# A change to a kernel

A Trainium2 kernel in Tile for eight cores. Each change is traced through the code before it is run; then its result is given, and at the end why.

## The inputs

From the reference program:

~~~python
D_MODEL = 1024
BATCH = 1
SEQ = 256
DEPTH = 2
GRID_W = 64
CTX_LEN = 256
N_EVEN = (DEPTH + 1) // 2
N_ODD = DEPTH // 2
N_MOD = 9
DEEPNORM_ALPHA = (2.0 * DEPTH) ** 0.25
DEEPNORM_BETA = (8.0 * DEPTH) ** -0.25
LN_EPS = 1e-5
RMS_EPS = 1e-6
MACARON_WEIGHT = 0.5
FFN_HIDDEN = ((8 * D_MODEL // 3 + 255) // 256) * 256
HYENA_WIDTH = D_MODEL // 2
HYENA_ORDER = 2
HYENA_FILTERS = HYENA_ORDER - 1
HYENA_PROJ = (HYENA_ORDER + 1) * HYENA_WIDTH
HYENA_BANDS = 16
HYENA_EMB = 1 + 2 * HYENA_BANDS
HYENA_FILTER_HIDDEN = 64
HYENA_FAST_DECAY = 0.3
HYENA_SLOW_DECAY = 1.5
HYENA_TARGET = 1e-2
GLA_WIDTH = D_MODEL - HYENA_WIDTH
GLA_HEADS = 4
GLA_DV = GLA_WIDTH // GLA_HEADS
GLA_DK = GLA_DV // 2
GLA_QK = GLA_HEADS * GLA_DK
GLA_RANK = 16
GLA_TAU = 16.0
GLA_CHUNK = 64
EVEN_SIZES = (HYENA_PROJ, GLA_QK, GLA_QK, GLA_WIDTH, GLA_WIDTH, GLA_RANK, GLA_RANK)
EVEN_IN = HYENA_PROJ + 2 * GLA_QK + 2 * GLA_WIDTH + 2 * GLA_RANK
ATTN_HEAD_DIM = 128
ATTN_KV_HEADS = 2
~~~

The reference program's inputs, by name, type and shape, before any split over the cores:

~~~text
x: bfloat16 [1, 256, 1024]
c: bfloat16 [1, 1024]
ctx: bfloat16 [1, 256, 1024]
c_ctx: bfloat16 [1024]
ada_w: bfloat16 [2, 1024, 9216]
ada_b: bfloat16 [2, 9216]
ln_g: bfloat16 [2, 3, 1024]
ln_b: bfloat16 [2, 3, 1024]
ffn_w1: bfloat16 [2, 2, 1024, 5632]
ffn_w2: bfloat16 [2, 2, 2816, 1024]
even_w_in: bfloat16 [1, 1024, 3104]
even_w_out: bfloat16 [1, 1024, 1024]
hyena_conv_w: bfloat16 [1, 3, 1536]
hyena_conv_b: bfloat16 [1, 1536]
hyena_f_w1: bfloat16 [1, 33, 64]
hyena_f_b1: bfloat16 [1, 64]
hyena_f_fr1: bfloat16 [1, 64]
hyena_f_w2: bfloat16 [1, 64, 64]
hyena_f_b2: bfloat16 [1, 64]
hyena_f_fr2: bfloat16 [1, 64]
hyena_f_w3: bfloat16 [1, 64, 1024]
hyena_f_b3: bfloat16 [1, 1024]
hyena_skip: bfloat16 [1, 1, 512]
gla_gate_up: bfloat16 [1, 2, 16, 256]
gla_gate_b: bfloat16 [1, 2, 256]
gla_norm_g: bfloat16 [1, 128]
attn_w_in: bfloat16 [1, 1024, 1536]
attn_w_out: bfloat16 [1, 1024, 1024]
attn_q_norm: bfloat16 [1, 128]
attn_k_norm: bfloat16 [1, 128]
~~~

## The kernel

This version passes the check below. Parts that the changes do not touch are left out, as marked.

~~~python
import math
import ml_dtypes
import numpy as np
import concourse.bass as bass
from concourse import mybir
ACT = mybir.ActivationFunctionType
ALU = mybir.AluOpType
AX = mybir.AxisListType
BF = mybir.dt.bfloat16
F32 = mybir.dt.float32
I32 = mybir.dt.int32
U16 = mybir.dt.uint16
G8 = [list(range(8))]
ALPHA = (2.0 * 2) ** 0.25
LN_EPS = 1e-5
RMS_EPS = 1e-6
FF = 2816
HF = 352
SZ = (128, 128, 96)
TWO_PI = 2.0 * math.pi
MAGIC = 12582912.0
RSQRT_SEED = float(0x5F3759DF)
def input_shard_spec():
    c8 = ("core_a", "core_b", "hbm")
    return {
        "ffn_w2": (None, None, c8, None),
        "attn_w_out": (None, c8, None),
    }
def _consts():
    f = np.float32
    L = 256
# ... lines 32 to 52 left out
    sb = (tp < tk).astype(f)
# ... lines 54 to 58 left out
    col = np.tile(np.arange(64, dtype=f), 4)
# ... lines 60 to 81 left out
def kernel(tc, ins, outs):
    nc = tc.nc
    out = outs[0]
    C = {k: nc.inline_tensor(v, name="kc_" + k) for k, v in _consts().items()}
# ... lines 86 to 90 left out
    V, S, P, T = nc.vector, nc.scalar, nc.gpsimd, nc.tensor
    from contextlib import ExitStack
    with ExitStack() as es:
# ... lines 94 to 100 left out
        def sb(name, shape, dt=BF):
            return wp.tile(list(shape), dt, name=name)
        SINGLE = ("osq", "ors", "ln_xc", "ln_rs", "snd", "rcv", "aT", "ac", "h0", "h1", "sn_", "we", "wo", "ga_", "la", "ot", "rp_", "pe", "pn")
        def rt(tag, shape, dt=BF):
            return (r1 if tag.startswith(SINGLE) else rot).tile(list(shape), dt, name=tag)
        def gu():
            return ps_gu.tile([128, 512], F32, name="gu")
        def py():
            return ps_y.tile([128, 512], F32, name="py")
        def pu():
            return ps_u.tile([128, 512], F32, name="pu")
        def pm(dt=F32):
            return ps_m.tile([128, 512 if dt == F32 else 1024], dt, name="pm")
        class Model:
            t = 0.0
            acc = 0.0
            last = None
            trig = None
            mile = None
            a0 = None
        md = Model()
        def after_(inst, other):
            tc.add_manual_dep(
                inst.ins,
                other.ins.name,
                mybir.DependencyInfo(mybir.DependencyClass.Sync, mybir.DependencyReason.DATA),
                reason="pace",
            )
        def keep_warm(n, behind=None):
            p = py()
            for i in range(n):
                x = T.matmul(p[:, 0:256], ident[:, 128:256], ident[:], start=True, stop=True)
                if i == 0 and behind is not None:
                    after_(x, behind)
            md.last = x
            md.t += 0.12 * n
        def mm(out_, lhsT, rhs, start=True, stop=True):
            n = 1
            for d in rhs.shape[1:]:
                n *= d
            md.acc += max(n, 56) * (4.0 if lhsT.dtype == F32 else 1.0) / 2400.0 * 1.2
            md.last = T.matmul(out_, lhsT, rhs, start=start, stop=stop)
        def tp(out_, in_, idn):
            md.acc += 128 / 2400.0 * 1.2
            md.last = T.transpose(out_, in_, idn)
        def after(inst, other):
            tc.add_manual_dep(
                inst.ins,
                other.ins.name,
                mybir.DependencyInfo(mybir.DependencyClass.Sync, mybir.DependencyReason.DATA),
                reason="paced load",
            )
# ... lines 153 to 157 left out
        S.dma_start(out=crow[0:8, :], in_=ins["c"].rearrange("b (k p) -> (b k) p", p=128))
        S.dma_start(out=crow[8:16, :], in_=ins["c_ctx"].rearrange("(k p) -> k p", p=128))
        ident = sb("ident", [128, 256])
        ld(out=ident[:], in_=C["pi"][:, :])
        I = ident[:, 128:256]
        PERM = ident[:, 0:128]
        groups = [(0, 0, 2), (0, 2, 3), (0, 5, 4), (1, 0, 5), (1, 5, 4)]
        ada_sb, adab_sb = {}, {}
        def load_ada(gi):
            l, s0, n = groups[gi]
            w = rt("adaw", [128, 8, n * 128])
            ada_sb[gi] = w
            bt = sb(f"adab{gi}", [1, n * 128])
            adab_sb[gi] = bt
            def piece(k0, kn):
                return lambda: [ld(out=w[:, k0 : k0 + kn, :], in_=ins["ada_w"][l, k0 * 128 : (k0 + kn) * 128, bass.ds(pid * (n * 128) + s0 * 1024, n * 128)].rearrange("(k p) f -> p k f", p=128))]
            def bias():
                return [ld(out=bt[:], in_=ins["ada_b"][l : l + 1, bass.ds(pid * (n * 128) + s0 * 1024, n * 128)])]
            ps = [(0.397 * n, piece(0, 4)), (0.397 * n, piece(4, 4)), (0.05, bias)]
            return ps
        def now(pieces):
            r = []
            for _, f in pieces:
                r += f()
            return r
        now(load_ada(0))
        xin = {}
        for st, nm in ((1, "ctx"), (0, "x")):
# ... lines 186 to 188 left out
        def load_w1(l, j):
            w = rot.tile([128, 8, 704], BF, name="w1")
            W1[l, j] = w
            def piece(h, kh):
                return lambda: [
                    ld(
                        out=w[:, kh * 4 : kh * 4 + 4, h * HF : (h + 1) * HF],
                        in_=ins["ffn_w1"][l, j, kh * 512 : kh * 512 + 512, bass.ds(pid * HF + h * FF, HF)].rearrange("(k p) f -> p k f", p=128),
                    )
                ]
            return [(1.1, piece(h, kh)) for h in range(2) for kh in range(2)]
        def load_w2(l, j):
            w = rot.tile([128, 3, 1024], BF, name="w2")
            W2[l, j] = w
            return [
                (0.8, lambda: [ld(out=w[:, 0, :], in_=ins["ffn_w2"][l, j, 0:128, :])]),
                (0.8, lambda: [ld(out=w[:, 1, :], in_=ins["ffn_w2"][l, j, 128:256, :])]),
                (0.6, lambda: [ld(out=w[0:96, 2, :], in_=ins["ffn_w2"][l, j, 256:352, :])]),
            ]
# ... lines 208 to 222 left out
        dec = sb("dec", [128, 2, 64], F32)
        CS = sb("CS", [128, 2, 512])
        GT = sb("GT", [128, 2, 2, 256])
        we = rt("we", [128, 8, 544])
        HYC, QC, GC, LC, KC, VC = 0, 192, 256, 320, 352, 416
        GUw = sb("GUw", [128, 128])
        P.memset(GUw[:], 0.0)
        GL = sb("GL", [128, 516], F32)
        TF, TB, SF, SB_ = (GL[:, i * 128 : (i + 1) * 128] for i in range(4))
        EXF, EXB = GL[:, 512:514], GL[:, 514:516]
        MK = sb("MK", [128, 256], U16)
        wo = rt("wo", [128, 2, 1024])
        RP = sb("RP", [128, 2, 256])
        def lde(c0, n, expr):
            return lambda: [ld(out=we[:, :, c0 : c0 + n], in_=ins["even_w_in"][0, :, bass.ds(expr, n)].rearrange("(k p) f -> p k f", p=128))]
        def ld_f3(h):
            return lambda: [
                ld(out=fw3[0:64, h * 64 : h * 64 + 64], in_=ins["hyena_f_w3"][0, :, bass.ds(pid * 64 + h * 512, 64)]),
                ld(out=fw3[64:65, h * 64 : h * 64 + 64], in_=ins["hyena_f_b3"][:, bass.ds(pid * 64 + h * 512, 64)]),
            ]
        def ld_gu(b0, d):
            cc = slice(d * 64, d * 64 + 64)
            return lambda: [
                ld(out=GUw[b0 + 16 * d : b0 + 16 * d + 16, cc], in_=ins["gla_gate_up"][0, d, :, bass.ds(head * 64, 64)]),
                ld(out=GUw[b0 + 32 : b0 + 33, cc], in_=ins["gla_gate_b"][0, d : d + 1, bass.ds(head * 64, 64)]),
            ]
        def one(out_, in_):
            return lambda: [ld(out=out_, in_=in_)]
# ... lines 251 to 271 left out
        for st in (0, 1):
# ... lines 273 to 302 left out
        for st in (0, 1):
# ... lines 304 to 306 left out
        for st in (0, 1):
# ... lines 308 to 320 left out
        S.dma_start(out=fT[:], in_=C["featsT"][:, :])
        fw1b, fw2b = sb("fw1b", [33, 64]), sb("fw2b", [64, 64])
        S.dma_start(out=fw1b[:], in_=ins["hyena_f_w1"][0])
        S.dma_start(out=fw2b[:], in_=ins["hyena_f_w2"][0])
# ... lines 325 to 331 left out
        def exch(dst, src, stream, **kw):
            with ExitStack() as sx:
                if md.trig is not None:
                    sx.enter_context(tc.issue_after(md.trig))
                cc = sx.enter_context(tc.collective(replica_groups=G8, shared_outs=[dst], sems=1, stream=stream))
                (r,) = cc.sems
                n = cc.remote_dma_broadcast_einops(dst, src, remote_sem=r, **kw)
                md.trig = [i for i in nc.cur_bb.bb.instructions if "HostgenTrigger" in type(i).__name__][-1]
                cc.wait_inc(r, n, acquire=[dst])
        def allgather(dst, src, stream):
            exch(dst, src, stream, repeat="R p f -> S p R f")
        def alltoall(dst, src, stream):
            exch(dst, src, stream, rearrange="R p S f -> S p R f")
        warmed = sb("warmed", [128, 8, 1], F32)
        allgather(warmed[:], warm[:], "warm")
        MODS = {}
        def ada(gi):
            l, s0, n = groups[gi]
            w, bt = ada_sb[gi], adab_sb[gi]
            p = pm()
            own = sb(f"adao{gi}", [128, n * 2], F32)
            for i in range(n):
                o = p[:, 4 * i : 4 * i + 4]
                mm(o, bt[:, i * 128 : (i + 1) * 128], one2[:], start=True, stop=False)
                for k in range(8):
                    mm(o, w[:, k, i * 128 : (i + 1) * 128], scT[:, k].rearrange("p h s -> p (h s)"), start=False, stop=(k == 7))
            V.tensor_reduce(own[:].rearrange("p (i s) -> p i s", s=2), p[:, 0 : 4 * n].rearrange("p (i h s) -> p i s h", h=2, s=2), axis=AX.X, op=ALU.add)
            full = sb(f"adaf{gi}", [128, 8, n * 2], F32)
            allgather(full[:], own[:], "ada")
            v = full[:].rearrange("p r (i s) -> p (r i) s", s=2)
            for s in range(n):
                MODS[l, s0 + s] = v[:, s * 8 : s * 8 + 8, :]
            return own
# ... lines 365 to 369 left out
        a0, a0p = {}, {}
        for st in (1, 0):
# ... lines 372 to 379 left out
        for st in (1, 0):
# ... lines 381 to 387 left out
        def load_z():
            pz = pu()
            pzb = pz[:].bitcast(BF)[:, 0:512].rearrange("p (d t) -> p d t", d=8)
            for dt in range(8):
                tp(pzb[:, dt, :], xown[:, dt * 128 : (dt + 1) * 128], I[0:64, 0:64])
            for st in (0, 1):
                z[st] = rt(f"z{st}", [128, 8, 32], F32)
                S.copy(z[st][:], pzb[:, :, st * 32 : st * 32 + 32])
# ... lines 396 to 401 left out
        def load_parA():
            pa2 = pm(BF)
            tp(pa2[:, 0:32], rowA[:], I[0:32, 0:32])
            with tc.issue_after(md.a0.ins):
                V.tensor_copy(parA[:], pa2[:, 0:32])
        def load_parB():
            with tc.issue_after(md.a0.ins):
                V.tensor_copy(rowB[96:128, 64:128], rowB[96:128, 0:64])
            pb_ = pm(BF)
            tp(pb_[:, 0:128], rowB[:], I)
            V.tensor_copy(parB[:], pb_[:, 0:128])
        def lng(l, s):
            i = (l * 3 + s) * 8
            return parB[:, i : i + 8], parB[:, 48 + i : 56 + i]
        GATES, NEXT = {}, {}
        def prep_gate(l, s, f, E=V):
            g = sb(f"gate{l}{s}", [128, 8, 2], F32)
            E.tensor_scalar(g[:], MODS[l, 3 * s + 2], f, None, ALU.mult)
            GATES[l, s] = g
        def prep_next(l, s, l2, s2, E=V):
            g, b = lng(l, s)
            gb = g.unsqueeze(2).broadcast_to([128, 8, 2])
            bb = b.unsqueeze(2).broadcast_to([128, 8, 2])
            t = sb(f"nt{l}{s}", [128, 8, 2], F32)
            gp = sb(f"ng{l}{s}", [128, 8, 2], F32)
            bp = sb(f"nb{l}{s}", [128, 8, 2], F32)
            E.tensor_scalar(t[:], MODS[l2, 3 * s2 + 1], 1.0, None, ALU.add)
            E.tensor_tensor(out=gp[:], in0=t[:], in1=gb, op=ALU.mult)
            E.tensor_tensor(out=bp[:], in0=t[:], in1=bb, op=ALU.mult)
            E.tensor_tensor(out=bp[:], in0=bp[:], in1=MODS[l2, 3 * s2], op=ALU.add)
            NEXT[l, s] = (gp, bp)
# ... lines 433 to 438 left out
        def sine(dst, src, b, fr):
            u = rt("la", [64, 256], F32)
            w = rt("ga_a", [64, 256], F32)
            V.tensor_scalar(u[:], src, parA[0:64, b : b + 1], parA[0:64, fr : fr + 1], ALU.add, ALU.mult)
            V.tensor_scalar(w[:], u[:], 1.0 / TWO_PI, MAGIC, ALU.mult, ALU.add)
            V.tensor_scalar(w[:], w[:], -MAGIC, -TWO_PI, ALU.add, ALU.mult)
            V.tensor_tensor(w[:], w[:], u[:], ALU.add)
            V.tensor_scalar(w[:], w[:], math.pi * (1 - 1e-7), -math.pi * (1 - 1e-7), ALU.min, ALU.max)
            S.activation(dst, w[:], ACT.Sin)
        KH = {}
        invn = sb("invn", [128, 1], F32)
        def hyena_filter():
            p = pm()
            mm(p[0:64, 0:256], fw1[:], fT[:], start=True, stop=True)
            sine(hA[0:64, :], p[0:64, 0:256], 16, 17)
            yield 4.0
            p = pm()
            mm(p[0:64, 0:256], fw2[:], hA[0:64, :], start=True, stop=True)
            sine(hB[0:64, :], p[0:64, 0:256], 18, 19)
            yield 4.0
            p = pm()
            for c in range(2):
                mm(p[:, c * 128 : c * 128 + 128], hB[:, c * 128 : c * 128 + 128], fw3[:], start=True, stop=True)
            k = sb("kfb", [128, 2, 2, 64], F32)
            V.tensor_tensor(k[:], p[:, 0:256].rearrange("p (c d f) -> p c d f", c=2, d=2), dec[:].unsqueeze(2).broadcast_to([128, 2, 2, 64]), ALU.mult)
            V.memset(k[0:1, 0, 1, :], 0.0)
            kq = sb("kq", [128, 2, 2, 64], F32)
            S.activation(kq[:].rearrange("p a b c -> p (a b c)"), k[:].rearrange("p a b c -> p (a b c)"), ACT.Square)
            e = sb("ke", [128, 2, 64])
            o = sb("ko", [128, 2, 64])
            V.tensor_tensor(e[:], k[:, :, 0, :], k[:, :, 1, :], ALU.add)
            V.tensor_tensor(o[:], k[:, :, 0, :], k[:, :, 1, :], ALU.subtract)
            yield 2.0
            p = pm()
            for b0 in (0, 64):
                i = 0
                for c in range(2):
                    for d in range(2):
                        mm(p[b0 : b0 + 64, 0:1], kq[:, c, d, :], ones1[:], start=(i == 0), stop=(i == 3))
                        i += 1
            nrm = sb("nrm", [128, 1], F32)
            V.tensor_scalar(nrm[:], p[:, 0:1], 1e-6, None, ALU.add)
            rsqrt(invn[:], nrm[:], 1, "kn")
            p = pm()
            pv = p[:].rearrange("p (f r c) -> p f r c", f=2, r=2)
            for ft in range(2):
                for r, src in ((0, e), (1, o)):
                    for c in range(2):
                        mm(pv[:, ft, r, 0:64], CS[:, c, r * 256 + ft * 128 : r * 256 + ft * 128 + 128], src[:, c, :], start=(c == 0), stop=(c == 1))
            for r, nm in ((0, "KR"), (1, "KI")):
                kk = sb(nm, [128, 2, 2, 128], F32)
                KH[nm] = kk
                for ri in range(2):
                    src = pv[:, :, r, 0:64].unsqueeze(2).broadcast_to([128, 2, 2, 64])
                    dst = kk[:, :, ri, :].rearrange("p f (s c) -> p f s c", s=2)
                    if ri == 0:
                        S.copy(dst, src)
                    else:
                        V.tensor_copy(dst, src)
        def rsqrt(dst, v, n, tag):
            y = rt("rsy" + tag, [128, n], F32)
            t = rt("rst" + tag, [128, n], F32)
            V.tensor_scalar(y[:].bitcast(I32), v.bitcast(I32), -0.5, RSQRT_SEED, ALU.mult, ALU.add)
            for it in range(2):
                V.tensor_tensor(t[:], y[:], y[:], ALU.mult)
                V.scalar_tensor_tensor(t[:], t[:], -0.5, v, ALU.mult, ALU.mult)
                V.scalar_tensor_tensor(dst if it == 1 else y[:], t[:], 1.5, y[:], ALU.add, ALU.mult)
        def send_partial(st, gate, f, rcv):
            snd = rt(f"snd{st}", [128, 8, 8, 32])
            if st in zlater:
                zlater.pop(st)()
            for dp in range(4):
                p = py()
                for i in range(2):
                    f(p[:, i * 256 : (i + 1) * 256], dp * 2 + i)
                for i in range(2):
                    dt = dp * 2 + i
                    src = p[:, i * 256 : (i + 1) * 256].rearrange("p (s t) -> p s t", s=8)
                    if dp != 2:
                        S.activation(snd[:, :, dt, :], src, ACT.Copy, scale=gate[:, dt, st : st + 1])
                    else:
                        V.tensor_scalar(snd[:, :, dt, :], src, gate[:, dt, st : st + 1], None, ALU.mult)
                if dp < 3:
                    yield ("tail", 0.0)
            yield ("tail", 0.8)
            alltoall(rcv[:], snd[:].rearrange("p s d t -> p s (d t)"), f"a2a{st}")
            yield ("tail", 2.6)
        zlater = {}
        def ln_tail(st, rcv, l, s, aT, last=False):
            p = pu()
            for r in range(8):
                mm(p[:, 0:256], I, rcv[:, r, :], start=(r == 0), stop=(r == 7))
            u = rt("ln_u", [128, 8, 32], F32)
            V.scalar_tensor_tensor(u[:].rearrange("p d t -> p (d t)"), z[st][:].rearrange("p d t -> p (d t)"), ALPHA, p[:, 0:256], ALU.mult, ALU.add)
            uq = rt("ln_uq", [128, 8, 2, 32])
            V.tensor_copy(uq[:, :, 0, :], u[:])
            S.activation(uq[:, :, 1, :], u[:], ACT.Square)
            yield ("tail", 0.8)
            stt = p[:, 256:320]
            for dt in range(8):
                mm(stt, onesD[:], uq[:, dt].rearrange("p c t -> p (c t)"), start=(dt == 0), stop=(dt == 7))
            msq = rt("ln_m2", [128, 32], F32)
            S.activation(msq[:], stt[:, 0:32], ACT.Square)
            v = rt("ln_v", [128, 32], F32)
            V.scalar_tensor_tensor(v[:], stt[:, 32:64], LN_EPS, msq[:], ALU.add, ALU.subtract)
            xc = rt(f"ln_xc{st}", [128, 8, 32], F32)
            V.tensor_tensor(xc[:], u[:], stt[:, 0:32].unsqueeze(1).broadcast_to([128, 8, 32]), ALU.subtract)
            rstd = rt(f"ln_rs{st}", [128, 32], F32)
            g, b = lng(l, s)
            if not last:
                gp, bp = NEXT[l, s]
                xg = rt("ln_xg", [128, 8, 32], F32)
                V.tensor_tensor(xg[:], xc[:], gp[:, :, st].unsqueeze(2).broadcast_to([128, 8, 32]), ALU.mult)
            rsqrt(rstd[:], v[:], 32, "ln")
            rb = rstd[:].unsqueeze(1).broadcast_to([128, 8, 32])
            zn = rt(f"z{st}", [128, 8, 32], F32)
            if not last:
                t = rt("ln_t", [128, 8, 32], F32)
                V.tensor_tensor(t[:], xg[:], rb, ALU.mult)
                ao = rt("ln_ao", [128, 8, 32])
                md.mile = V.tensor_tensor(ao[:], t[:], bp[:, :, st].unsqueeze(2).broadcast_to([128, 8, 32]), ALU.add)
            n = rt("ln_n", [128, 8, 32], F32)
            def update_z():
                V.tensor_tensor(n[:], xc[:], rb, ALU.mult)
                V.tensor_tensor(n[:], n[:], g.unsqueeze(2).broadcast_to([128, 8, 32]), ALU.mult)
                V.tensor_tensor(zn[:], n[:], b.unsqueeze(2).broadcast_to([128, 8, 32]), ALU.add)
                z[st] = zn
            if last:
                update_z()
                return
            zlater[st] = update_z
            yield ("tail", 3.4)
            allgather(aT[:].rearrange("p r d t -> p r (d t)"), ao[:].rearrange("p d t -> p (d t)"), f"ag{st}")
            yield 2.9
        def ffn(st, l, j, rhs, gate):
            w1, w2 = W1[l, j], W2[l, j]
            h = rt(f"h{st}", [128, 3, 256])
            for t in range(3):
                n = SZ[t]
                p = gu()
                for e in range(2):
                    for k in range(8):
                        mm(p[0:n, e * 256 : e * 256 + 256], w1[:, k, e * HF + t * 128 : e * HF + t * 128 + n], rhs(k), start=(k == 0), stop=(k == 7))
                    if e == 0:
                        yield "mid"
                sg = rt("sg", [128, 256], F32)
                S.activation(sg[0:n, :], p[0:n, 0:256], ACT.Silu)
                V.tensor_tensor(h[0:n, t, :], sg[0:n, :], p[0:n, 256:512], ALU.mult)
                yield 0.0 if t < 2 else ("tail", 0.8)
            done(("silu", l, j, st), 0.0)
            def f(o, dt):
                for t in range(3):
                    n = SZ[t]
                    mm(o, w2[0:n, t, dt * 128 : (dt + 1) * 128], h[0:n, t, :], start=(t == 0), stop=(t == 2))
            rcv = rt(f"rcv{st}", [128, 8, 256])
            yield ("wait", ("gate", l, 0 if j == 0 else 2))
            yield from send_partial(st, GATES[l, 0 if j == 0 else 2], f, rcv)
            return rcv
        def new_aT(st):
            return rt(f"aT{st}", [128, 8, 8, 32])
        def rhs_of(aT):
            return lambda k: aT[:, :, k, :]
        def tok_contig(aT):
            ac = rt("ac", [128, 8, 256])
            V.tensor_copy(ac[:, 0:4].rearrange("p d (r t) -> p d r t", r=8), aT[:, :, 0:4, :].rearrange("p r d t -> p d r t"))
            V.tensor_copy(ac[:, 4:8].rearrange("p d (r t) -> p d r t", r=8), aT[:, :, 4:8, :].rearrange("p r d t -> p d r t"))
            return ac
        HG = {st: sb(f"HG{st}", [128, 256]) for st in (0, 1)}
        def hrow(st):
            return slice(0, 64) if st == 0 else slice(64, 128)
        def grow(st):
            return slice(64, 128) if st == 0 else slice(0, 64)
        sil = sb("sil", [128, 256], F32)
        qin, kin, vsb, exx, dS = {}, {}, {}, {}, {}
        def gla_a(st, aT, filler=None):
            rhs = rhs_of(aT)
            r = grow(st)
            lo_r = slice(64, 96) if st == 1 else slice(0, 32)
            lo_k = slice(64, 97) if st == 1 else slice(0, 33)
            p = gu()
            if st == 1:
                for k in range(8):
                    mm(p[0:96, 0:256], we[:, k, GC : GC + 96], rhs(k), start=(k == 0), stop=(k == 7))
            else:
                for k in range(8):
                    mm(p[0:32, 0:256], we[:, k, LC : LC + 32], rhs(k), start=(k == 0), stop=(k == 7))
                    mm(p[64:128, 0:256], we[:, k, GC : GC + 64], rhs(k), start=(k == 0), stop=(k == 7))
            V.tensor_copy(lo_sb[st][lo_r, :], p[lo_r, 0:256])
            gg = rt("ga_g", [128, 256], F32)
            S.copy(gg[r, :], p[r, 0:256])
            yield ("lock", 0.0)
            pqk = gu()
            for k in range(8):
                mm(pqk[0:64, 0:256], we[:, k, QC : QC + 64], rhs(k), start=(k == 0), stop=(k == 7))
                mm(pqk[64:128, 0:256], we[:, k, QC : QC + 64], rhs(k), start=(k == 0), stop=(k == 7))
            yield ("lock", 0.0)
            px = pm()
            for c in range(2):
# ... lines 637 to 642 left out
            lg = rt("lg", [128, 2, 128], F32)
            V.scalar_tensor_tensor(lg[:].rearrange("p c d -> p (c d)"), x, 0.0, la[:], ALU.min, ALU.subtract)
            for k in range(8):
                mm(pqk[0:64, 256:512], we[:, k, KC : KC + 64], rhs(k), start=(k == 0), stop=(k == 7))
                mm(pqk[64:128, 256:512], we[:, k, KC : KC + 64], rhs(k), start=(k == 0), stop=(k == 7))
            yield ("lock", 0.0)
            ac = tok_contig(aT)
            pvk = py()
            pv = pvk[:, 0:384].rearrange("p (c f) -> p c f", c=2)
            for c in range(2):
                if c == 1:
                    yield ("lock", 0.0)
                for k in range(8):
                    mm(pv[:, c, :], ac[:, k, c * 128 : c * 128 + 128], we[:, k, KC : KC + 192], start=(k == 0), stop=(k == 7))
            vsb[st] = sb(f"vsb{st}", [128, 2, 128])
            if st == 1:
                S.copy(vsb[st][:], pv[:, :, 64:192])
            else:
                S.copy(vsb[st][:, :, 0:64], pv[:, :, 128:192])
                S.copy(vsb[st][:, :, 64:128], pv[:, :, 64:128])
# ... lines 663 to 718 left out
        def states_ctx():
            for d in range(2):
                r = slice(d * 64, d * 64 + 64)
                a, b = (0, 1) if d == 0 else (1, 0)
                ec, dc = exx[1], dS[1]
                V.tensor_scalar(Sst[r, b, :], dc[r, a, :], ec[r, b, 0:1], None, ALU.mult)
                for o, q in ((0, 64), (64, 0)):
                    V.scalar_tensor_tensor(Sx[r, o : o + 64], dc[r, a, q : q + 64], ec[r, b, 1:2], dc[r, b, q : q + 64], ALU.mult, ALU.add)
        def states_main():
            for d in range(2):
                r = slice(d * 64, d * 64 + 64)
                a, b = (0, 1) if d == 0 else (1, 0)
                em, dm = exx[0], dS[0]
                V.tensor_scalar(Sst[r, 2 + a, :], Sx[r, :], em[r, a, 0:1], None, ALU.mult)
                V.scalar_tensor_tensor(S2[r, :], Sx[r, :], em[r, a, 1:2], dm[r, a, :], ALU.mult, ALU.add)
                V.tensor_scalar(Sst[r, 2 + b, :], S2[r, :], em[r, b, 0:1], None, ALU.mult)
        def gla_out(st):
            r = grow(st)
            p = gu()
            for c in range(2):
                cc = slice(c * 128, c * 128 + 128)
                mm(p[:, cc], vsb[st][:, c, :], att_sb[st][:, 0, c, :], start=True, stop=False)
                mm(p[:, cc], vsb[st][:, c, :], att_sb[st][:, 1, c, :], start=False, stop=False)
                mm(p[:, cc], Sst[:, (2 if st == 0 else 0) + c, :], qin[st][:, cc], start=False, stop=True)
            sq = rt("osq0", [128, 256])
            S.activation(sq[:], p[:, 0:256], ACT.Square)
            yield 0.7
            ms = pm()
            mm(ms[:, 0:256], onesV[:], sq[:])
            rs = rt("ors0", [128, 256], F32)
            S.activation(rs[:], ms[:, 0:256], ACT.Ln, bias=eps_rms[:])
            S.activation(rs[:], rs[:], ACT.Exp, scale=-0.5)
            t = rt("rp_t0", [128, 256], F32)
            V.scalar_tensor_tensor(t[r, :], p[r, 0:256], parB[r, 109:110], sil[r, :], ALU.mult, ALU.mult)
            V.tensor_tensor(HG[st][r, :], t[r, :], rs[r, :], ALU.mult)
            yield 1.6
        hy = {}
        def hyena_proj(aT0, aT1):
            rm, rx = rhs_of(aT0), rhs_of(aT1)
            pp = [gu(), py()]
            loc = [pp[0][:, 0:256], pp[0][:, 256:512], pp[1][:, 0:256]]
            u = [sb(f"hu{p}", [128, 256], F32) for p in range(3)]
            hy["u"] = u
            for p in range(3):
                for k in range(8):
                    w = we[:, k, HYC + 64 * p : HYC + 64 * p + 64]
                    mm(loc[p][0:64], w, rm(k), start=(k == 0), stop=(k == 7))
                    mm(loc[p][64:128], w, rx(k), start=(k == 0), stop=(k == 7))
                cw = lambda tap: parB[:, 96 + tap * 3 + p : 97 + tap * 3 + p]
                S.activation(u[p][:], loc[p], ACT.Identity, scale=cw(1), bias=parB[:, 105 + p : 106 + p])
                V.scalar_tensor_tensor(u[p][:, 1:256], loc[p][:, 0:255], cw(0), u[p][:, 1:256], ALU.mult, ALU.add)
                V.scalar_tensor_tensor(u[p][:, 0:255], loc[p][:, 1:256], cw(2), u[p][:, 0:255], ALU.mult, ALU.add)
            zb = sb("hz", [128, 256])
            hy["zb"] = zb
            V.tensor_tensor(zb[:], u[0][:], u[1][:], ALU.mult)
            zs = sb("hzs", [128, 256], F32)
            hy["zs"] = zs
            S.activation(zs[:], zb[:], ACT.Copy, scale=parB[:, 108:109])
        def hyena_rest():
            zb, zs, u = hy["zb"], hy["zs"], hy["u"]
            pt = pm(BF)
            for c in range(2):
                tp(pt[:, c * 128 : c * 128 + 128], zb[:, c * 128 : c * 128 + 128], I)
            zT = sb("hzT", [128, 2, 128])
            V.tensor_copy(zT[:].rearrange("p c f -> p (c f)"), pt[:, 0:256])
            yield 0.5
            pz = py()
            pv = pz[:].rearrange("p (f r c) -> p f r c", f=2, r=2)
            for ft in range(2):
                for r in range(2):
                    for c in range(2):
                        mm(pv[:, ft, r, :], CS[:, c, r * 256 + ft * 128 : r * 256 + ft * 128 + 128], zT[:, c, :], start=(c == 0), stop=(c == 1))
            A = sb("hA_", [128, 2, 2, 128], F32)
            B = sb("hB_", [128, 2, 2, 128], F32)
            fl = lambda t: t[:].rearrange("p f r c -> p (f r c)")
            V.tensor_tensor(fl(A), pz[:], fl(KH["KR"]), ALU.mult)
            V.tensor_tensor(fl(B), pz[:], fl(KH["KI"]), ALU.mult)
            Y = sb("hY", [128, 2, 2, 128])
            V.tensor_tensor(Y[:, :, 0, :], A[:, :, 0, :], B[:, :, 1, :], ALU.subtract)
            V.tensor_tensor(Y[:, :, 1, :], A[:, :, 1, :], B[:, :, 0, :], ALU.add)
            yield 2.2
            p = pm()
            i = 0
            for ft in range(2):
                for r in range(2):
                    mm(p[:, 0:256], Y[:, ft, r, :], GT[:, ft, r, :], start=(i == 0), stop=(i == 3))
                    i += 1
            t = sb("hyt", [128, 256], F32)
            V.scalar_tensor_tensor(t[:], p[:, 0:256], invn[:], zs[:], ALU.mult, ALU.add)
            for st in (1, 0):
                r = hrow(st)
                V.tensor_tensor(HG[st][r, :], t[r, :], u[2][r, :], ALU.mult)
            done("hy", 1.2)
        def w_out(st):
            def f(o, dt):
                mm(o, wo[:, st, dt * 128 : (dt + 1) * 128], HG[st][:])
            rcv = rt(f"rcv{st}", [128, 8, 256])
            yield from send_partial(st, GATES[0, 1], f, rcv)
            return rcv
        vat = sb("vat", [128, 4, 128])
# ... lines 819 to 836 left out
        def attn_v(st, aT):
            ac = tok_contig(aT)
            p = py()
            for c in range(2):
                for k in range(8):
                    mm(p[:, c * 128 : c * 128 + 128], ac[:, k, c * 128 : c * 128 + 128], wa[:, k, 256:384], start=(k == 0), stop=(k == 7))
            S.copy(vat[:, st * 2 : st * 2 + 2, :].rearrange("p c f -> p (c f)"), p[:, 0:256])
        def attn_ctx(aT):
            rhs = rhs_of(aT)
            p = gu()
            for k in range(8):
                mm(p[:, 0:256], wa[:, k, 128:256], rhs(k), start=(k == 0), stop=(k == 7))
            kat[1] = sb("kat1", [128, 256])
            g = rms_scale([p[:, 0:256]], "c")
            next(g)
            attn_v(1, aT)
            (rs,) = next(g)
            V.scalar_tensor_tensor(kat[1][:], p[:, 0:256], kng, rs[:], ALU.mult, ALU.mult)
            yield 0.0
        def attn_main(aT):
# ... lines 857 to 921 left out
            def f(o, dt):
                mm(o, wao[:, dt * 128 : (dt + 1) * 128], oT[:])
            rcv = rt("rcv0", [128, 8, 256])
            yield from send_partial(0, GATES[1, 1], f, rcv)
            return rcv
        DONE = {}
        LAT = {}
        AT = {}
        def done(key, lat):
            DONE[key] = md.t + md.acc + lat
        def task_ctx():
            rcv = yield from ffn(1, 0, 0, lambda k: a0[1][:, k, :], None)
            AT[1] = new_aT(1)
            yield from ln_tail(1, rcv, 0, 0, AT[1])
            yield ("wait", ("silu", 0, 0, 0))
            S.preload_act_table_set("natural_log_exp_and_others")
            yield from gla_a(1, AT[1])
            states_ctx()
            done("ctx_ga", 0.0)
            yield ("unlock", 2.0)
            yield from gla_out(1)
            done("ctx_gla", 0.0)
            yield ("wait", "hy")
            rcv = yield from w_out(1)
            AT[1] = new_aT(1)
            yield from ln_tail(1, rcv, 0, 1, AT[1])
            yield ("wait", "silu_tab")
            rcv = yield from ffn(1, 0, 1, rhs_of(AT[1]), None)
            AT[1] = new_aT(1)
            yield from ln_tail(1, rcv, 0, 2, AT[1])
            rcv = yield from ffn(1, 1, 0, rhs_of(AT[1]), None)
            AT[1] = new_aT(1)
            yield from ln_tail(1, rcv, 1, 0, AT[1])
            yield ("wait", ("silu", 1, 0, 0))
            S.preload_act_table_set("natural_log_exp_and_others")
            yield from attn_ctx(AT[1])
            done("ctx_kv", 0.0)
        def task_main():
            rcv = yield from ffn(0, 0, 0, lambda k: a0[0][:, k, :], None)
            AT[0] = new_aT(0)
            yield from ln_tail(0, rcv, 0, 0, AT[0])
            yield ("wait", "ctx_ga")
            yield from gla_a(0, AT[0], lambda: hyena_proj(AT[0], AT[1]))
            states_main()
            yield ("unlock", 0.0)
            yield from hyena_rest()
            yield 0.3
            yield from gla_out(0)
            rcv = yield from w_out(0)
            S.preload_act_table_set("silu_and_others")
            done("silu_tab", 0.0)
            AT[0] = new_aT(0)
            yield from ln_tail(0, rcv, 0, 1, AT[0])
            rcv = yield from ffn(0, 0, 1, rhs_of(AT[0]), None)
            AT[0] = new_aT(0)
            yield from ln_tail(0, rcv, 0, 2, AT[0])
            rcv = yield from ffn(0, 1, 0, rhs_of(AT[0]), None)
            AT[0] = new_aT(0)
            yield from ln_tail(0, rcv, 1, 0, AT[0])
            yield ("wait", "ctx_kv")
            rcv = yield from attn_main(AT[0])
            S.preload_act_table_set("silu_and_others")
            AT[0] = new_aT(0)
            yield from ln_tail(0, rcv, 1, 1, AT[0])
            rcv = yield from ffn(0, 1, 1, rhs_of(AT[0]), None)
            yield from ln_tail(0, rcv, 1, 2, None, last=True)
        def task_side():
            load_parA()
            fl = hyena_filter()
            next(fl)
            yield 3.9
            ada(1)
            prep_gate(0, 0, 0.5, P)
            done(("gate", 0, 0), 3.0)
            yield 0.0
            next(fl)
            yield 5.0
            load_z()
            load_parB()
            prep_next(0, 0, 0, 1, P)
            yield ("wait", ("silu", 0, 0, 0))
            yield from fl
            ada(2)
            yield 6.0
            prep_gate(0, 1, 1.0)
            prep_next(0, 1, 0, 2)
            prep_gate(0, 2, 0.5)
            done(("gate", 0, 2), 0.0)
            yield ("wait", "silu_tab")
            yield 4.0
            ada(3)
            yield 6.0
            prep_next(0, 2, 1, 0)
            prep_gate(1, 0, 0.5)
            prep_next(1, 0, 1, 1)
            done(("gate", 1, 0), 0.0)
            yield ("wait", ("silu", 1, 0, 1))
            ada(4)
            yield 6.0
            prep_gate(1, 1, 1.0)
            prep_next(1, 1, 1, 2)
            prep_gate(1, 2, 0.5)
            done(("gate", 1, 2), 0.0)
        def run(tasks):
            st = [dict(g=g, ready=r, prio=i, tail=False, wait=None) for i, (g, r) in enumerate(tasks)]
            lock = None
            owner = None
            next_load = [10.0]
            while st:
                cand = []
                for x in st:
                    if x["wait"] is not None:
                        if x["wait"] not in DONE:
                            continue
                        x["ready"] = max(x["ready"], DONE[x["wait"]])
                        x["wait"] = None
                    if lock is not None and x is not lock and not x["tail"]:
                        continue
# ... lines 1040 to 1053 left out
                while paced and md.t >= next_load[0]:
                    est, f = paced.pop(0)
                    for i in f():
                        after(i, md.last)
                    next_load[0] = max(next_load[0], md.t - 4.0) + est * PACE
                md.acc = 0.0
                x["tail"] = False
                if x is lock and owner != "long":
                    lock = None
# ... lines 1063 to 1076 left out
                elif isinstance(y, tuple) and y[0] == "unlock":
                    lock, owner = None, None
                    x["ready"] = md.t + y[1]
                elif isinstance(y, tuple) and y[0] == "tail":
                    x["tail"] = True
                    x["ready"] = md.t + y[1]
                elif isinstance(y, tuple):
                    x["wait"] = y[1]
                    x["ready"] = md.t
                else:
                    x["ready"] = md.t + y
            while paced:
                for i in paced.pop(0)[1]():
                    pass
        PACE = 1.5
        md.t = 13.0
        run([(task_side(), 13.0), (task_ctx(), 13.0), (task_main(), 13.0)])
        print("model", md.t)
        zf = sb("zf", [128, 8, 32])
        V.tensor_copy(zf[:], z[0][:])
        pobs = [py()[:].bitcast(BF), gu()[:].bitcast(BF)]
        for dt in range(8):
            tp(pobs[dt // 4][0:32, (dt % 4) * 128 : (dt % 4 + 1) * 128], zf[:, dt, :], I)
        oo = rt("snd0", [32, 1024])
        for h, tag in ((0, "we"), (1, "adaw")):
            hs = slice(h * 512, h * 512 + 512)
            (V.tensor_copy if h == 0 else S.copy)(oo[:, hs], pobs[h][0:32, 0:512])
            of = rt(tag, [32, 8, 512])
            allgather(of[:], oo[:, hs], f"ag{h}")
            nc.sync.dma_start(out=out[0].rearrange("(r p) f -> p r f", p=32)[:, :, hs], in_=of[:])
~~~

## The check

Each version is built for the chip and then run in the instruction-level simulator with its race detector on. The run must end, and the outputs must be finite and agree with the reference within bounds. A version can fail by a data race, a semaphore race, a deadlock, NaN or inf, wrong values, a read of memory that it has not written, or a refusal by the build. The simulator fills memory that was never written with NaN and refuses most reads of bytes that still belong to an earlier tile. Tile gives a tile its slot at its first write; tiles of one tag take their slots in the order in which the code first writes them, while other ready work may be reordered; a deadlock over slots is found when the kernel is built.

## Change 1, to the kernel above

~~~diff
--- before.py
+++ after.py
@@ -117,6 +117,7 @@
             last = None
             trig = None
             mile = None
+            loads = []
             a0 = None
         md = Model()
         def after_(inst, other):
@@ -223,8 +224,9 @@
         dec = sb("dec", [128, 2, 64], F32)
         CS = sb("CS", [128, 2, 512])
         GT = sb("GT", [128, 2, 2, 256])
-        we = rt("we", [128, 8, 544])
-        HYC, QC, GC, LC, KC, VC = 0, 192, 256, 320, 352, 416
+        we = rt("we", [128, 8, 736])
+        HYC, QD, QC, LP, GC, LC, KD, KC, VC = 0, 192, 256, 320, 384, 448, 480, 544, 608
+        P.memset(we[:, :, LP + 32 : LP + 64], 0.0)
         GUw = sb("GUw", [128, 128])
         P.memset(GUw[:], 0.0)
         GL = sb("GL", [128, 516], F32)
@@ -503,7 +505,7 @@
                 V.tensor_tensor(t[:], y[:], y[:], ALU.mult)
                 V.scalar_tensor_tensor(t[:], t[:], -0.5, v, ALU.mult, ALU.mult)
                 V.scalar_tensor_tensor(dst if it == 1 else y[:], t[:], 1.5, y[:], ALU.add, ALU.mult)
-        def send_partial(st, gate, f, rcv):
+        def send_partial(st, gate, f, rcv, sent=None):
             snd = rt(f"snd{st}", [128, 8, 8, 32])
             if st in zlater:
                 zlater.pop(st)()
@@ -520,6 +522,8 @@
                         V.tensor_scalar(snd[:, :, dt, :], src, gate[:, dt, st : st + 1], None, ALU.mult)
                 if dp < 3:
                     yield ("tail", 0.0)
+            if sent:
+                sent()
             yield ("tail", 0.8)
             alltoall(rcv[:], snd[:].rearrange("p s d t -> p s (d t)"), f"a2a{st}")
             yield ("tail", 2.6)
@@ -528,17 +532,21 @@
             p = pu()
             for r in range(8):
                 mm(p[:, 0:256], I, rcv[:, r, :], start=(r == 0), stop=(r == 7))
+            hp = ExitStack()
+            hp.enter_context(tc.high_priority())
             u = rt("ln_u", [128, 8, 32], F32)
             V.scalar_tensor_tensor(u[:].rearrange("p d t -> p (d t)"), z[st][:].rearrange("p d t -> p (d t)"), ALPHA, p[:, 0:256], ALU.mult, ALU.add)
             uq = rt("ln_uq", [128, 8, 2, 32])
             V.tensor_copy(uq[:, :, 0, :], u[:])
             S.activation(uq[:, :, 1, :], u[:], ACT.Square)
+            hp.close()
             yield ("tail", 0.8)
             stt = p[:, 256:320]
             for dt in range(8):
                 mm(stt, onesD[:], uq[:, dt].rearrange("p c t -> p (c t)"), start=(dt == 0), stop=(dt == 7))
             msq = rt("ln_m2", [128, 32], F32)
             S.activation(msq[:], stt[:, 0:32], ACT.Square)
+            hp.enter_context(tc.high_priority())
             v = rt("ln_v", [128, 32], F32)
             V.scalar_tensor_tensor(v[:], stt[:, 32:64], LN_EPS, msq[:], ALU.add, ALU.subtract)
             xc = rt(f"ln_xc{st}", [128, 8, 32], F32)
@@ -557,6 +565,7 @@
                 V.tensor_tensor(t[:], xg[:], rb, ALU.mult)
                 ao = rt("ln_ao", [128, 8, 32])
                 md.mile = V.tensor_tensor(ao[:], t[:], bp[:, :, st].unsqueeze(2).broadcast_to([128, 8, 32]), ALU.add)
+            hp.close()
             n = rt("ln_n", [128, 8, 32], F32)
             def update_z():
                 V.tensor_tensor(n[:], xc[:], rb, ALU.mult)
@@ -567,10 +576,10 @@
                 update_z()
                 return
             zlater[st] = update_z
-            yield ("tail", 3.4)
+            yield ("tail", 2.8)
             allgather(aT[:].rearrange("p r d t -> p r (d t)"), ao[:].rearrange("p d t -> p (d t)"), f"ag{st}")
             yield 2.9
-        def ffn(st, l, j, rhs, gate):
+        def ffn(st, l, j, rhs, gate, sent=None):
             w1, w2 = W1[l, j], W2[l, j]
             h = rt(f"h{st}", [128, 3, 256])
             for t in range(3):
@@ -592,7 +601,7 @@
                     mm(o, w2[0:n, t, dt * 128 : (dt + 1) * 128], h[0:n, t, :], start=(t == 0), stop=(t == 2))
             rcv = rt(f"rcv{st}", [128, 8, 256])
             yield ("wait", ("gate", l, 0 if j == 0 else 2))
-            yield from send_partial(st, GATES[l, 0 if j == 0 else 2], f, rcv)
+            yield from send_partial(st, GATES[l, 0 if j == 0 else 2], f, rcv, sent)
             return rcv
         def new_aT(st):
             return rt(f"aT{st}", [128, 8, 8, 32])
@@ -610,6 +619,9 @@
             return slice(64, 128) if st == 0 else slice(0, 64)
         sil = sb("sil", [128, 256], F32)
         qin, kin, vsb, exx, dS = {}, {}, {}, {}, {}
+        def lo_copy():
+            for a, b, n in ((LP, LC, 32), (QD, QC, 64), (KD, KC, 64)):
+                V.tensor_copy(we[:, :, a : a + n], we[:, :, b : b + n])
         def gla_a(st, aT, filler=None):
             rhs = rhs_of(aT)
             r = grow(st)
@@ -621,16 +633,14 @@
                     mm(p[0:96, 0:256], we[:, k, GC : GC + 96], rhs(k), start=(k == 0), stop=(k == 7))
             else:
                 for k in range(8):
-                    mm(p[0:32, 0:256], we[:, k, LC : LC + 32], rhs(k), start=(k == 0), stop=(k == 7))
-                    mm(p[64:128, 0:256], we[:, k, GC : GC + 64], rhs(k), start=(k == 0), stop=(k == 7))
+                    mm(p[:, 0:256], we[:, k, LP : LP + 128], rhs(k), start=(k == 0), stop=(k == 7))
             V.tensor_copy(lo_sb[st][lo_r, :], p[lo_r, 0:256])
             gg = rt("ga_g", [128, 256], F32)
             S.copy(gg[r, :], p[r, 0:256])
             yield ("lock", 0.0)
             pqk = gu()
             for k in range(8):
-                mm(pqk[0:64, 0:256], we[:, k, QC : QC + 64], rhs(k), start=(k == 0), stop=(k == 7))
-                mm(pqk[64:128, 0:256], we[:, k, QC : QC + 64], rhs(k), start=(k == 0), stop=(k == 7))
+                mm(pqk[:, 0:256], we[:, k, QD : QD + 128], rhs(k), start=(k == 0), stop=(k == 7))
             yield ("lock", 0.0)
             px = pm()
             for c in range(2):
@@ -643,8 +653,7 @@
             lg = rt("lg", [128, 2, 128], F32)
             V.scalar_tensor_tensor(lg[:].rearrange("p c d -> p (c d)"), x, 0.0, la[:], ALU.min, ALU.subtract)
             for k in range(8):
-                mm(pqk[0:64, 256:512], we[:, k, KC : KC + 64], rhs(k), start=(k == 0), stop=(k == 7))
-                mm(pqk[64:128, 256:512], we[:, k, KC : KC + 64], rhs(k), start=(k == 0), stop=(k == 7))
+                mm(pqk[:, 256:512], we[:, k, KD : KD + 128], rhs(k), start=(k == 0), stop=(k == 7))
             yield ("lock", 0.0)
             ac = tok_contig(aT)
             pvk = py()
@@ -753,24 +762,31 @@
             V.tensor_tensor(HG[st][r, :], t[r, :], rs[r, :], ALU.mult)
             yield 1.6
         hy = {}
-        def hyena_proj(aT0, aT1):
-            rm, rx = rhs_of(aT0), rhs_of(aT1)
+        def hyena_ctx(aT1):
+            rx = rhs_of(aT1)
             pp = [gu(), py()]
-            loc = [pp[0][:, 0:256], pp[0][:, 256:512], pp[1][:, 0:256]]
+            hy["loc"] = loc = [pp[0][:, 0:256], pp[0][:, 256:512], pp[1][:, 0:256]]
+            for p in range(3):
+                for k in range(8):
+                    w = we[:, k, HYC + 64 * p : HYC + 64 * p + 64]
+                    mm(loc[p][64:128], w, rx(k), start=(k == 0), stop=(k == 7))
+        def hyena_main(aT0):
+            rm = rhs_of(aT0)
+            loc = hy["loc"]
             u = [sb(f"hu{p}", [128, 256], F32) for p in range(3)]
             hy["u"] = u
             for p in range(3):
                 for k in range(8):
                     w = we[:, k, HYC + 64 * p : HYC + 64 * p + 64]
                     mm(loc[p][0:64], w, rm(k), start=(k == 0), stop=(k == 7))
-                    mm(loc[p][64:128], w, rx(k), start=(k == 0), stop=(k == 7))
                 cw = lambda tap: parB[:, 96 + tap * 3 + p : 97 + tap * 3 + p]
                 S.activation(u[p][:], loc[p], ACT.Identity, scale=cw(1), bias=parB[:, 105 + p : 106 + p])
-                V.scalar_tensor_tensor(u[p][:, 1:256], loc[p][:, 0:255], cw(0), u[p][:, 1:256], ALU.mult, ALU.add)
-                V.scalar_tensor_tensor(u[p][:, 0:255], loc[p][:, 1:256], cw(2), u[p][:, 0:255], ALU.mult, ALU.add)
-            zb = sb("hz", [128, 256])
-            hy["zb"] = zb
-            V.tensor_tensor(zb[:], u[0][:], u[1][:], ALU.mult)
+                with tc.high_priority():
+                    V.scalar_tensor_tensor(u[p][:, 1:256], loc[p][:, 0:255], cw(0), u[p][:, 1:256], ALU.mult, ALU.add)
+                    V.scalar_tensor_tensor(u[p][:, 0:255], loc[p][:, 1:256], cw(2), u[p][:, 0:255], ALU.mult, ALU.add)
+                    if p == 1:
+                        hy["zb"] = zb = sb("hz", [128, 256])
+                        V.tensor_tensor(zb[:], u[0][:], u[1][:], ALU.mult)
             zs = sb("hzs", [128, 256], F32)
             hy["zs"] = zs
             S.activation(zs[:], zb[:], ACT.Copy, scale=parB[:, 108:109])
@@ -780,9 +796,10 @@
             for c in range(2):
                 tp(pt[:, c * 128 : c * 128 + 128], zb[:, c * 128 : c * 128 + 128], I)
             zT = sb("hzT", [128, 2, 128])
-            V.tensor_copy(zT[:].rearrange("p c f -> p (c f)"), pt[:, 0:256])
-            yield 0.5
-            pz = py()
+            with tc.high_priority():
+                V.tensor_copy(zT[:].rearrange("p c f -> p (c f)"), pt[:, 0:256])
+            yield ("tail", 0.5)
+            pz = pu()
             pv = pz[:].rearrange("p (f r c) -> p f r c", f=2, r=2)
             for ft in range(2):
                 for r in range(2):
@@ -791,12 +808,13 @@
             A = sb("hA_", [128, 2, 2, 128], F32)
             B = sb("hB_", [128, 2, 2, 128], F32)
             fl = lambda t: t[:].rearrange("p f r c -> p (f r c)")
-            V.tensor_tensor(fl(A), pz[:], fl(KH["KR"]), ALU.mult)
-            V.tensor_tensor(fl(B), pz[:], fl(KH["KI"]), ALU.mult)
-            Y = sb("hY", [128, 2, 2, 128])
-            V.tensor_tensor(Y[:, :, 0, :], A[:, :, 0, :], B[:, :, 1, :], ALU.subtract)
-            V.tensor_tensor(Y[:, :, 1, :], A[:, :, 1, :], B[:, :, 0, :], ALU.add)
-            yield 2.2
+            with tc.high_priority():
+                V.tensor_tensor(fl(A), pz[:], fl(KH["KR"]), ALU.mult)
+                V.tensor_tensor(fl(B), pz[:], fl(KH["KI"]), ALU.mult)
+                Y = sb("hY", [128, 2, 2, 128])
+                V.tensor_tensor(Y[:, :, 0, :], A[:, :, 0, :], B[:, :, 1, :], ALU.subtract)
+                V.tensor_tensor(Y[:, :, 1, :], A[:, :, 1, :], B[:, :, 0, :], ALU.add)
+            yield ("tail", 2.2)
             p = pm()
             i = 0
             for ft in range(2):
@@ -804,10 +822,11 @@
                     mm(p[:, 0:256], Y[:, ft, r, :], GT[:, ft, r, :], start=(i == 0), stop=(i == 3))
                     i += 1
             t = sb("hyt", [128, 256], F32)
-            V.scalar_tensor_tensor(t[:], p[:, 0:256], invn[:], zs[:], ALU.mult, ALU.add)
-            for st in (1, 0):
-                r = hrow(st)
-                V.tensor_tensor(HG[st][r, :], t[r, :], u[2][r, :], ALU.mult)
+            with tc.high_priority():
+                V.scalar_tensor_tensor(t[:], p[:, 0:256], invn[:], zs[:], ALU.mult, ALU.add)
+                for st in (1, 0):
+                    r = hrow(st)
+                    V.tensor_tensor(HG[st][r, :], t[r, :], u[2][r, :], ALU.mult)
             done("hy", 1.2)
         def w_out(st):
             def f(o, dt):
@@ -933,15 +952,17 @@
             rcv = yield from ffn(1, 0, 0, lambda k: a0[1][:, k, :], None)
             AT[1] = new_aT(1)
             yield from ln_tail(1, rcv, 0, 0, AT[1])
-            yield ("wait", ("silu", 0, 0, 0))
-            S.preload_act_table_set("natural_log_exp_and_others")
-            yield from gla_a(1, AT[1])
+            yield ("wait", "main_sent")
+            lo_copy()
+            yield from gla_a(1, AT[1], lambda: hyena_ctx(AT[1]))
             states_ctx()
             done("ctx_ga", 0.0)
             yield ("unlock", 2.0)
             yield from gla_out(1)
             done("ctx_gla", 0.0)
+            yield ("wait", "main_cs")
             yield ("wait", "hy")
+            yield ("tail", 0.0)
             rcv = yield from w_out(1)
             AT[1] = new_aT(1)
             yield from ln_tail(1, rcv, 0, 1, AT[1])
@@ -957,16 +978,21 @@
             yield from attn_ctx(AT[1])
             done("ctx_kv", 0.0)
         def task_main():
-            rcv = yield from ffn(0, 0, 0, lambda k: a0[0][:, k, :], None)
+            def sent():
+                S.preload_act_table_set("natural_log_exp_and_others")
+                done("main_sent", 0.0)
+            rcv = yield from ffn(0, 0, 0, lambda k: a0[0][:, k, :], None, sent)
             AT[0] = new_aT(0)
             yield from ln_tail(0, rcv, 0, 0, AT[0])
             yield ("wait", "ctx_ga")
-            yield from gla_a(0, AT[0], lambda: hyena_proj(AT[0], AT[1]))
+            hyena_main(AT[0])
+            done("hymain", 3.0)
+            yield from gla_a(0, AT[0])
             states_main()
-            yield ("unlock", 0.0)
-            yield from hyena_rest()
-            yield 0.3
+            done("main_cs", 0.0)
+            yield ("unlock", 1.0)
             yield from gla_out(0)
+            yield ("wait", "hy")
             rcv = yield from w_out(0)
             S.preload_act_table_set("silu_and_others")
             done("silu_tab", 0.0)
@@ -985,6 +1011,10 @@
             yield from ln_tail(0, rcv, 1, 1, AT[0])
             rcv = yield from ffn(0, 1, 1, rhs_of(AT[0]), None)
             yield from ln_tail(0, rcv, 1, 2, None, last=True)
+        def task_hy():
+            yield ("wait", "hymain")
+            yield ("tail", 3.0)
+            yield from hyena_rest()
         def task_side():
             load_parA()
             fl = hyena_filter()
@@ -999,8 +1029,9 @@
             load_z()
             load_parB()
             prep_next(0, 0, 0, 1, P)
-            yield ("wait", ("silu", 0, 0, 0))
+            yield ("wait", "main_sent")
             yield from fl
+            yield ("wait", "ctx_ga")
             ada(2)
             yield 6.0
             prep_gate(0, 1, 1.0)
@@ -1055,6 +1086,10 @@
                     est, f = paced.pop(0)
                     for i in f():
                         after(i, md.last)
+                        if len(md.loads) >= 2:
+                            after(i, md.loads[-2])
+                        if est > 0.3:
+                            md.loads.append(i)
                     next_load[0] = max(next_load[0], md.t - 4.0) + est * PACE
                 md.acc = 0.0
                 x["tail"] = False
@@ -1090,7 +1125,7 @@
                     pass
         PACE = 1.5
         md.t = 13.0
-        run([(task_side(), 13.0), (task_ctx(), 13.0), (task_main(), 13.0)])
+        run([(task_side(), 13.0), (task_ctx(), 13.0), (task_main(), 13.0), (task_hy(), 13.0)])
         print("model", md.t)
         zf = sb("zf", [128, 8, 32])
         V.tensor_copy(zf[:], z[0][:])
~~~

### Trace

1. Hunks in order.
 - `Model` gains a list `loads`.
 - Tile `we` (tag "we") grows from 544 to 736 columns, with offsets HYC 0, QD 192, QC 256, LP 320, GC 384, LC 448, KD 480, KC 544, VC 608. GpSimd zeroes columns 352:384.
 - `send_partial` and `ffn` take a callback `sent`.
 - `ln_tail` gets two priority regions, and one yield becomes 2.8.
 - `lo_copy` is new, and `gla_a` uses 128-wide stationary slices.
 - `hyena_proj` splits into `hyena_ctx` and `hyena_main`, holding a gu and a py bank between them.
 - `hyena_rest` takes `pu()` for the spectrum and yields tails.
 - The tasks get keys main_sent, hymain and main_cs, plus `task_hy`.
 - Paced loads get an edge to the load two back.

2. Is the column map right? HY occupies 0:192, QD 192:256, QC 256:320, LP 320:384 (32 copied, 32 zero), G 384:448, L 448:480, KD 480:544, K 544:608 and V 608:736. The st 1 slice `GC : GC + 96` is 384:480, G then L, matching lo rows 64:96. The st 0 slice `LP : LP + 128` is 320:448: lo on rows 0:32, zeros on 32:64, G on 64:128, matching `lo_r = slice(0, 32)` and `grow(0)`. `QD : QD + 128` is Q twice and `KD : KD + 128` is K twice. `we[:, k, KC : KC + 192]` is 544:736, K then V, and the tile ends at 736. The map agrees with every printed reader.

3. Who writes LP, QD and KD before the first read? `lo_copy()` runs in `task_ctx` immediately before `gla_a(1, ...)`. It copies 32 columns 448→320, 64 columns 256→192 and 64 columns 544→480, with source and destination disjoint in each. The zeros come from `P.memset` directly after the tile is made. The LC, QC and KC loads sit in left-out lines; the passing `gla_a(1)` read the same columns, and it now starts later, behind main_sent. The operands are bf16 SBUF on VectorE and GpSimd, at most one input each, starting at partition 0. All 128 output rows of the st 0 matmul are therefore defined.

4. Space: `we` grows by 192·8·2 = 3072 bytes per partition. The final `rt("we", [32, 8, 512])` needs 8192 bytes, below the new 11776. The total cannot be formed because the pools are not printed, so this stays a small open risk.

5. Does the split hyena accumulation lose bits? `hyena_ctx` writes `loc[p][64:128]`, quadrants 2 and 3, each group closed at k = 7. Later `hyena_main` writes `loc[p][0:64]`, quadrants 0 and 1, with start at k = 0. The Trainium skill states that a starting matmul clears the bits of its bank only in the quadrants it writes, and not the data. loc[0] and loc[1] share a bank; in `hyena_ctx`, group 0 ends before group 1 starts. The context half survives until `S.activation(u[p][:], loc[p], ...)`.

6. Can the held gu and py banks starve something that `hyena_main` needs? `hyena_main` needs AT[0], which comes from main's `ln_tail`. That uses `pu()`, and main's `py()` tiles were already written before main_sent, ahead of `hyena_ctx`. What remains of `gla_a(1)` needs at most pqk (gu) and pvk (py) beside the held ones in the printed lines. The old filler already held a gu beside pqk, so gu has two slots or more. The call place of the filler and lines 663 to 718 are left out, so any further gu or py tile there is unseen. In the printed lines one free slot of each tag is enough.

7. Python order: does `hyena_main` find its names? `hy["loc"]` is set by `hyena_ctx` inside `gla_a(1)`, before `done("ctx_ga")`, which main waits for. `zb` is bound at p = 1, when u[0] and u[1] are complete, and is used for `zs` after the loop. `parB` is loaded by the side task before its main_sent wait, and main's `ln_tail` already needs the z and NEXT made around it.

8. Does `hyena_rest` find KH and invn? The side task runs `yield from fl` after main_sent: one step, 2.0, then the final step. `gla_a(1)` may hold the lock meanwhile, but it unlocks after ctx_ga, when side has long been ready at priority 0. `task_hy` first waits for hymain, which is set in the step where main next yields a lock; not being a tail then, it is skipped until the unlock. It then still waits 3.0. KH comes first, as far as the printed part of `run` shows.

9. Is GATES[0, 1] present at `w_out(0)`? Side now does `ada(2)` after ctx_ga, then `yield 6.0`, then `prep_gate(0, 1, 1.0)`. Main meanwhile runs `hyena_main` (24 matmuls, about 3 in model time), all of `gla_a(0)` (at least 40 matmuls, 5 more), an unlock at 1.0, `gla_out(0)` with 0.7 and 1.6, then the wait for "hy". That key needs 3.0 + 0.5 + 2.2 after hy first runs, plus 1.2. Side is ready well before. NEXT[0, 1] comes from the same step.

10. Circular waits among tasks? ctx waits for main_sent; main reaches it needing only gate (0, 0) from side. Main waits for ctx_ga, given before ctx waits for main_cs. `task_hy` waits only for hymain, and both streams wait for hy. The chain has no cycle.

11. Load edges: can `after(i, md.loads[-2])` close a cycle? The target is always traced earlier. A cycle would need an older tile whose last reader depends on a load traced later. Of the readers that moved, `ada(2)` reads only its own weights, bias and scT, so its own operands need no later load. The list of paced loads is left out, so this rests on the printed readers.

12. Priority regions: both are closed before a yield (`hp.close()` stands before `yield ("tail", 0.8)` and before `update_z`). Dependencies still order the data, and tags keep their first-write order. `pz = pu()` in `hyena_rest` follows main's finished `ln_tail`, and ctx's next `ln_tail` waits for hy. Each VectorE instruction there has one PSUM tensor input: pz with KH in SBUF, or p with zs.

13. Activation tables: the preload moves into `sent`, after main's last gating Copy. The context Silu of that layer precedes `ctx`'s main_sent wait in its own task. A load precedes any activation that needs one, so this costs time at most.

14. No fault follows from the printed lines. The riskiest access is the read of `loc[p]` rows 64:128 long after `hyena_ctx` wrote them; the disjoint quadrants and `hy["loc"]` set before ctx_ga close it. The residue is unseen PSUM use in `gla_a`, and space. The forecast is a pass.

Verdict before the run: it passes the check (chance of passing: 73 in 100).

### Result

The version passed the check.

## Why change 1 passed

A near version read memory that it had not written, or went out of bounds:

~~~text
concourse.bass_interp.WorkerFailure: Worker process crashed during simulation: 1 (exit code 1), 2 (exit code 1), 3 (exit code 1), 4 (exit code 1), 5 (exit code 1), 6 (exit code 1), 7 (exit code 1), 8 (exit code 1)
Worker 1 raised RuntimeError: Attempt to read data for sbuf tensor HG0_348 (id: 72) accessed memory that's partially uninitialized
(The other workers' errors are in this exception's `raised`, and on stderr.)
~~~

From that version to this one:

~~~diff
--- before.py
+++ after.py
@@ -993,4 +993,5 @@
             yield ("unlock", 1.0)
             yield from gla_out(0)
+            yield ("wait", "hy")
             rcv = yield from w_out(0)
             S.preload_act_table_set("silu_and_others")
~~~

`w_out(0)` multiplies by all 128 rows of `HG[st][:]`, and two tasks fill `HG[0]`. `gla_out(0)` writes `grow(0)`, rows 64:128. `hyena_rest` writes `hrow(0)`, rows 0:64, in its last step, just before `done("hy", 1.2)`.

In the first kernel `yield from hyena_rest()` stood in `task_main` ahead of `w_out(0)`, so program order within one task protected the read. The change moves it to `task_hy`. Tile derives read-after-write edges from accesses in the order in which they are traced, so a matmul traced before the hyena write does not wait for it. What fixes that order is now `yield ("wait", "hy")` in `task_main`: `run` skips a task whose key is not in `DONE`.

The near version differs only by lacking that line. After the unlock, main's printed delays are 1.0, 0.7 and 1.6, 3.3 in all; `task_hy` asks for 3.0, 0.5 and 2.2, 5.7 in all, before its last step. The message names `HG0_348` as "partially uninitialized", which fits rows 64:128 written and rows 0:64 not. The only printed reader of `HG[0]` is the matmul in `w_out(0)`; the message does not name the instruction. `w_out(1)` has its own wait on "hy".

On a chip. No chip run of this version is shown, and a pass in the simulator leaves that open.

The trace in hindsight. The forecast was right. Two steps are worded too widely, without harm to their conclusions. Step 12 gives each VectorE instruction of `hyena_rest` one PSUM input, but the two writes of `Y` and the two of `HG` take none, so the count is at most one. Step 11 leaves out that `ada(2)` also reads `one2`. The real risk was not examined, however: steps 9 and 10 mention the wait for "hy" only for timing and cycles, and no step asks who writes rows 0:64 of `HG[0]` before `w_out(0)`. Step 14 calls the held `loc[p]` rows the riskiest access; the near run shows that `HG[0]` was one line from failing.

The pass settles, for the simulated run, the doubts left open on space (step 4), PSUM slots (step 6) and load edges (step 11). Steps 6, 8, 9 and 11 rested partly on left-out lines: the rest of `gla_a`, the candidate choice in `run`, and the paced list.

To carry over. When a change moves the writer of part of a shared tile out of the reader's generator task into another task, list every row range the reader takes and check that, for each write in another task, a wait on a key set after that write is traced before the read.
